# A change to a kernel

A Trainium2 kernel in raw Bass. Each change is traced through the code before it is run; then its result is given, and at the end why.

## The inputs

From the reference program:

~~~python
D_MODEL = 1024
BATCH = 1
SEQ = 256
DEPTH = 1
HEAD_DIM = 64
BLOCK_Q = 128
N_SB_HEADS = 4
DIL_PATTERNS = ((128, 1), (512, 4), (2048, 16))
N_DIL_GROUPS = len(DIL_PATTERNS)
N_DIL_HEADS = 4
N_FOX_HEADS = 4
N_DIFF_HEADS = 4
DIFF_QK_DIM = HEAD_DIM // 2
N_BRANCH = 4
BRANCH_WIDTH = 4 * HEAD_DIM
D_FF = 4 * D_MODEL
RMS_EPS = 1e-6
N_ALIBI = N_DIL_GROUPS * N_DIL_HEADS + N_DIFF_HEADS
SB_W = N_SB_HEADS * HEAD_DIM
DIL_W = N_DIL_GROUPS * N_DIL_HEADS * HEAD_DIM
FOX_W = N_FOX_HEADS * HEAD_DIM
DIFF_QK_W = N_DIFF_HEADS * 2 * DIFF_QK_DIM
DIFF_V_W = N_DIFF_HEADS * HEAD_DIM
GATE_W = N_BRANCH * D_MODEL
SPLIT_SIZES = (SB_W,) * 3 + (DIL_W,) * 3 + (FOX_W,) * 3 + (N_FOX_HEADS,) + (DIFF_QK_W, DIFF_QK_W, DIFF_V_W) + (GATE_W,)
D_IN = sum(SPLIT_SIZES)
SPLIT_OFFSETS = tuple(sum(SPLIT_SIZES[:i + 1]) for i in range(len(SPLIT_SIZES) - 1))
D_MIX = D_MODEL
ATTN_WIDTH = D_MIX // 2
CONV_WIDTH = D_MIX - ATTN_WIDTH
N_HEADS = 8
CONV_KERNEL = 31
MOBA_BLOCK = 256
def setup_inputs(seed=0):
    out = dict(first_inputs(seed))
    for name, value in second_inputs(seed + 1).items():
        if name != "x":
            out[name + "_2"] = value
    return out
def setup_inputs(seed=0):
    import zlib
    import numpy as np
    out = dict(_drawn_inputs(seed))
    spreads = {}
    factors = {'lambda_k1': 2.991,
     'lambda_q2': 5.798,
     'lambda_k2': 5.549,
     'norm1_g_2': 5.032,
     'glu_b_2': 5.659,
     'q_norm_g_2': 8.0,
     'k_norm_g_2': 8.0,
     'dw_b_2': 10.284,
     'conv_ln_g_2': 18.052,
     'conv_ln_b_2': 20.333,
     'norm2_g_2': 3.906}
    for name, (base, spread) in spreads.items():
        noise = np.random.default_rng([zlib.crc32(name.encode()), seed]).standard_normal(out[name].shape)
        drawn = base * np.exp(spread * noise) if base else spread * noise
        out[name] = __import__('jax').numpy.asarray(drawn.astype(out[name].dtype))
    for name, factor in factors.items():
        out[name] = (out[name] * factor).astype(out[name].dtype)
    return out
~~~

## The kernel

This version passes the check below. Parts that the changes do not touch are left out, as marked.

~~~python
import concourse.bass as bass
from concourse import mybir
from contextlib import ExitStack
F32 = mybir.dt.float32
F32R = mybir.dt.float32r
ALU = mybir.AluOpType
ACT = mybir.ActivationFunctionType
AX = mybir.AxisListType
D = 1024
S = 256
EPS = 1e-6
DFF1 = 4096
# ... lines 13 to 21 left out
CST = {}
def _layout():
# ... lines 24 to 30 stand in the diff
    n = 0
    for name, w in (("ident", 128), ("maskF", 256)):
# ... lines 33 to 43 left out
PAIRS = {0: [(0, "qk", 0, 0.125), (256, "qk", 2, 1.0)],
# ... lines 45 to 49 left out
         6: [(0, "qk", 16, 0.125), (256, "qk", 18, 1.0)],
         7: [(0, "v", 1024, None)],
# ... lines 52 to 58 stand in the diff
PLAIN = [(0, 0), (0, 1), (1, 0), (1, 1)]
def order1(c):
# ... lines 61 to 66 left out
def timetable1():
    bg = {s: [] for s in range(72)}
# ... lines 69 to 97 left out
    rank = {"wr": 0, "so": 0, "fq": 0, "nl": 0}
    for s in bg:
# ... lines 100 to 124 stand in the diff
        self.e = e
        self.had = {}
    def wait_ge(self, sem, v):
        if v > self.had.get(sem.num, 0):
            self.e.wait_ge(sem, v)
            self.had[sem.num] = v
# ... lines 131 to 137 stand in the diff
    N0, N1 = CST["_n0"], CST["_n1"]
    raw = sb("raw", [128, NRAW, 2048])
# ... lines 140 to 144 left out
    ys = sb("ys", [128, 2, D])
    par = sb("par", [128, NPAR])
    cst = sb("cst", [128, N0])
# ... lines 148 to 150 left out
    with ExitStack() as r2:
# ... lines 152 to 161 left out
        nlf = sb("nlf", [128, 2, 128], c=r1)
# ... lines 163 to 182 stand in the diff
        g2.close()
    b = [ctx.enter_context(nc.psum_tensor(f"b{i}", [128, 512], F32)) for i in range(3)]
    SS = ctx.enter_context(nc.psum_tensor("SS", [128, 1024], F32))
    TT = ctx.enter_context(nc.psum_tensor("TT", [128, 1024], F32))
    OO = ctx.enter_context(nc.psum_tensor("OO", [128, 512], F32))
    bank = {0: b[0][:], 1: b[1][:], 2: b[2][:], 3: SS[:, 0:512], 4: SS[:, 512:1024],
            5: TT[:, 0:512], 6: TT[:, 512:1024], 7: OO[:]}
# ... lines 190 to 197 stand in the diff
    s_ut, s_rt, s_cp = sem("s_uturn"), sem("s_rturn"), sem("s_convpe")
    s_az, s_at, s_ap, s_l1, s_l2 = sem("s_a_scores"), sem("s_a_turn"), sem("s_a_pv"), sem("s_ln1"), sem("s_ln2")
    s_hi, s_xh, s_ev, s_sq = sem("s_whi"), sem("s_xhi"), sem("s_evac"), sem("s_squares")
# ... lines 201 to 220 stand in the diff
        return par[:, o + i:o + i + n]
    ident = cst[:, 0:128]
# ... lines 223 to 238 left out
    unit_of = {}
    def group(i, *tag):
        unit_of[tag] = i
# ... lines 242 to 299 left out
    def done(*tag):
        return groups[tag] + 1
# ... lines 302 to 310 left out
    RS = {key: i for i, key in enumerate(["r1", "d0", "d1", "r2", "r3", "r4", "q0", "q1", "q2", "q3", "l0", "l1", "r5"])}
# ... lines 312 to 322 left out
    stat_s = [stat(2) for _ in range(8)]
# ... lines 324 to 329 left out
    gg = stat(8)
# ... lines 331 to 340 stand in the diff
    def qk_tile(i):
# ... lines 342 to 344 left out
    def rope_buf(i):
        rt = (PT2, S2)[i % 2].rearrange("p a b -> p (a b)")
        return rt[:, 0:512], rt[:, 512:1024]
# ... lines 348 to 363 left out
    zbank, tbank, obank = {}, {}, {}
    block = ctx.enter_context(nc.Block())
    @block.sync
    def _(e):
# ... lines 368 to 381 left out
        e.dma_start(cst[:, 128:N0], cst_d[:, 128:N0]).then_inc(d_cs1, 16)
        e.dma_start(cs1[:], cst_d[:, N0:N0 + N1]).then_inc(d_cs1, 16)
        at = unit_of["up", 1, 0, 0]
        for i in range(NRAW, nu):
            if i == at:
                w.wait_ge(s_mix, 4)
# ... lines 388 to 393 stand in the diff
            w.wait_ge(s_res, 12 + k + 1)
            e.dma_start(o_v[:, t, 512 * n:512 * n + 512], xr[:, t, 512 * n:512 * n + 512]).then_inc(d_out, 16)
        w.wait_ge(d_out, 64)
    @block.tensor
    def _(e):
        w = Gate(e)
        gone = {}
        def clear(bk):
            if bk in gone:
                w.wait_ge(*gone[bk])
        def turn4(dst, src, n=4):
            for k in range(n):
                ins = e.transpose(dst[:, 128 * k:128 * k + 128], src[:, 128 * k:128 * k + 128], ident)
            return ins
        def turn_x(key, src, n=4):
# ... lines 409 to 616 left out
        gone[0], gone[1] = (s_ev, 35), (s_ev, 36)
# ... lines 618 to 653 left out
        def up(name, j, src, hi, lo, first, tail=None):
# ... lines 655 to 675 left out
        gone[1] = (s_gm, 14)
        gone[2] = (s_gm, 15)
        for j in range(8):
# ... lines 679 to 682 left out
            for t in range(2):
                w.wait_ge(s_up, 2 * j + t + 1)
                turn_x(("H", j, t), ust[:, j % 2, t, :])
# ... lines 686 to 692 stand in the diff
        def rturn(i):
            w.wait_ge(s_ra, i + 1)
            clear(5)
# ... lines 696 to 717 stand in the diff
            clear(bk)
            p = 64 * (h % 2)
            Z, q, k = bank[bk], qk2T[p:p + 64, h // 2, :], qk2T[p:p + 64, 4 + h // 2, :]
            e.matmul(Z[:, 0:128], q[:, 0:128], k[:, 0:128], start=True, stop=True)
            e.matmul(Z[:, 128:384], q[:, 128:256], k, start=True, stop=True).then_inc(s_az, 1)
            gone[bk] = (s_ae, h + 1)
        def at(h):
            bk = tbank["a", h] = next_t()
            w.wait_ge(s_ae, h + 1)
            clear(bk)
            turn4(bank[bk], S2[:, h % 3, :], 3).then_inc(s_at, 1)
            gone[bk] = (s_ac, h + 1)
        def ap(h):
            w.wait_ge(s_ev, 36 + 10)
            w.wait_ge(s_ac, h + 1)
            clear(2)
            P, v = PT2[:, h % 2, :], V2[:, :, 64 * h:64 * h + 64]
            e.matmul(bank[2][:, 0:64], P[:, 0:128], v[:, 0, :], start=True, stop=True)
            e.matmul(bank[2][:, 64:128], P[:, 128:256], v[:, 0, :], start=True, stop=False)
            e.matmul(bank[2][:, 64:128], P[:, 256:384], v[:, 1, :], start=False, stop=True).then_inc(s_ap, 1)
            gone[2] = (s_aw, h + 1)
        def stages2(s):
            for name, i in BG2[s]:
                if name == "gt":
                    ut(i, 1)
                elif name == "ut":
# ... lines 744 to 757 stand in the diff
                w.wait_ge(s_xl, X["N2", t, ui] + 1)
                if ui == 0 and i == 0:
                    clear(t)
                elif ui == 0:
                    w.wait_ge(s_ev, 36 + 2 * (i - 1) + t + 1)
                product(("p2", i, ui, t), Ahi, Alo, 4 * ui, t, lambda c0, t=t: bank[t], ui == 0, ui == 1)
                if i == 0 and q == 0:
# ... lines 765 to 794 stand in the diff
                w.wait_ge(s_xl, X["Y", t, 1] + 1)
                product(("wo2", 1, n, t), Bhi, Blo, 4, t, lambda c0, bk=bk: bank[bk], False, True)
# ... lines 797 to 814 left out
    def _(e):
        w = Gate(e)
        n_own = [0]
        def own(ins):
            ins.then_inc(s_act, 1)
            n_own[0] += 1
            return n_own[0]
# ... lines 822 to 836 left out
        def x_hi(key, src=None):
            hi, lo, kc0, t, nk = xplace(key)
            ph, _ = split_view(hi, lo, kc0, t, nk)
            if src is None:
                w.wait_ge(s_xt, XT[key] + 1)
                src = bank[xbank[key]][:, 0:128 * nk].rearrange("p (k q) -> p k q", k=nk)
            e.copy(ph, src).then_inc(s_xh, 1)
# ... lines 844 to 894 left out
        def x(n):
# ... lines 896 to 898 left out
            if kind == "diff":
                for c in range(2):
                    P = Sb[:, n % 2, m * c:m * c + m]
                    ins = e.activation(P, P, ACT.Exp, bias=stat_m[i][:, c:c + 1], accum_out=stat_s[i][:, c:c + 1])
            else:
                P = Sb[:, n % 2, 0:128 * blocks_of(n)]
# ... lines 905 to 977 left out
        def out_proj(name, norm, o):
            for n in range(2):
                for t in range(2):
                    after(name, 0, n, t)
# ... lines 982 to 987 stand in the diff
                    if (t, n) != (0, 0):
# ... lines 989 to 1032 left out
                turn2(*PLAIN[k - 1])
        def evac2(i, t):
# ... lines 1035 to 1048 stand in the diff
            w.wait_ge(s_ut, t + 1)
            for k in range(4):
                ins = e.activation(ca[:, k, 128 * t:128 * t + 128], bank[tbank["u", 1, t]][:, 128 * k:128 * k + 128],
# ... lines 1052 to 1085 stand in the diff
            w.wait_ge(s_am, h + 1)
            w.wait_ge(s_at, h - 2)
            e.activation(P[:, 0:128], Z[:, 0:128], ACT.Exp, bias=nm[:, 0:1], accum_out=l[:, 0:1])
            e.activation(P[:, 128:384], Z[:, 128:384], ACT.Exp, bias=nm[:, 1:2], accum_out=l[:, 1:2]).then_inc(s_ae, 1)
        def ac(h):
# ... lines 1091 to 1110 stand in the diff
                if i == 0 and q == 0:
                    turn2(1, 1)
# ... lines 1113 to 1116 left out
                    evac2(i - 1, 1)
                if q == (2 if i == 0 else 3):
# ... lines 1119 to 1136 stand in the diff
            w.wait_ge(s_mm, done("g", j, 1, t))
            w.wait_ge(s_rs, RS["r5"] + 1)
            w.wait_ge(s_u2, 2 * (j - 1) + t + 1)
            e.activation(ys[:, t, 0:n], bank[1 + t][:, 0:n], ACT.Silu, scale=r5_[:, t:t + 1]).then_inc(s_sg, 1)
# ... lines 1141 to 1160 left out
    def _(e):
        w = Gate(e)
        n_own = [0]
        def own(ins):
            ins.then_inc(s_dve, 1)
            n_own[0] += 1
            return n_own[0]
# ... lines 1168 to 1182 left out
        def x_lo(key, src=None):
            hi, lo, kc0, t, nk = xplace(key)
            ph, pl = split_view(hi, lo, kc0, t, nk)
            if src is None:
                src = bank[xbank[key]][:, 0:128 * nk].rearrange("p (k q) -> p k q", k=nk)
            w.wait_ge(s_xh, X[key] + 1)
            e.tensor_tensor(pl, src, ph.bitcast(F32), ALU.subtract).then_inc(s_xl, 1)
# ... lines 1190 to 1194 left out
        def variance(key, v, src, count):
            e.tensor_scalar(v, src, 1.0 / count, EPS, ALU.mult, ALU.add).then_inc(s_var, 1)
# ... lines 1197 to 1232 left out
            e.tensor_tensor(Sb[:, h % 2, 0:384], bank[zbank["sb", h]][:, 0:384], c1("MB"), ALU.add).then_inc(s_sm, 1)
# ... lines 1234 to 1240 left out
            e.tensor_tensor(zm, zm, bank[tbank["sb", h]][:, 0:384], ALU.subtract).then_inc(s_su, 1)
# ... lines 1242 to 1244 left out
                ins = e.tensor_copy(ys[:, qb, 64 * h:64 * h + 64], bank[obank["sb", h]][:, 64 * qb:64 * qb + 64])
            ins.then_inc(s_so, 1)
        def z(n):
# ... lines 1248 to 1256 left out
            if kind == "dil":
                P = Sb[:, n % 2, 0:3 * m]
                for g in range(3):
                    ins = e.scalar_tensor_tensor(
                        out=P[:, m * g:m * g + m], in0=c1("DD", 384 * g + off, m), scalar=-SL_DIL[g][h],
                        in1=SS[:, m * g:m * g + m], op0=ALU.mult, op1=ALU.add)
            elif kind == "fox":
                w.wait_ge(s_fq, 1)
                P = Sb[:, n % 2, 0:m]
                ins = e.scalar_tensor_tensor(
                    out=P, in0=bank[zbank[n]][:, 0:m], scalar=cumq[:, 4 * qb + h:4 * qb + h + 1],
                    in1=maskF[:, 256 - m:256], op0=ALU.add, op1=ALU.add)
            else:
                P = Sb[:, n % 2, 0:2 * m]
                for c in range(2):
                    ins = e.scalar_tensor_tensor(
# ... lines 1273 to 1407 left out
        def out_proj(name, norm, base, gain):
            for n in range(2):
                for t in range(2):
                    before(name, 0, n, t)
                    if name == "wo" and (n, t) == (0, 0):
                        gated(*last)
# ... lines 1414 to 1419 stand in the diff
                    w.wait_ge(s_mm, done(name, 1, n, t))
# ... lines 1421 to 1432 left out
        def tables():
            w.wait_ge(d_par2, 16)
            for qk in range(2):
                g = par2[:, 1024 + 64 * qk:1088 + 64 * qk]
                for t in range(2):
# ... lines 1438 to 1440 left out
                    ins = e.tensor_tensor(RT2[:, o + 32:o + 64], par2[:, 1312 + 64 * t:1344 + 64 * t], g[:, 0:32],
                                          ALU.mult)
            ins.then_inc(s_rr, 1)
        for j in range(8):
            for q, (ui, t) in enumerate(FIRST if j == 0 else PLAIN):
                before("up", j, ui, t)
                if j == 0 and q == 0:
                    gained(("N1", 1, 1), pcol("g_mlp", 4, 4))
# ... lines 1449 to 1457 stand in the diff
            for t in range(2):
                if j >= 2:
                    w.wait_ge(s_mm, done("dn", j - 2, 1, 1))
# ... lines 1461 to 1488 left out
        def r0(i):
            w1, w2 = rope_buf(i)
            w.wait_ge(s_rq, i + 1)
            k = own(e.tensor_reduce(rp8[i], w1.rearrange("p (h d) -> p h d", h=8), AX.X, ALU.add))
            w.wait_ge(s_dve, k)
            variance(f"q{i}", rpv[i], rp8[i], 64)
# ... lines 1495 to 1501 stand in the diff
            sA = RT2[:, of:of + 32].unsqueeze(1).broadcast_to([128, 8, 32])
            sB = RT2[:, of + 32:of + 64].unsqueeze(1).broadcast_to([128, 8, 32])
            w.wait_ge(s_rs, RS[f"q{i}"] + 1)
            k = own(e.tensor_tensor(o3_, o3_, rpr[i].unsqueeze(2).broadcast_to([128, 8, 64]), ALU.mult))
            w.wait_ge(s_dve, k)
# ... lines 1507 to 1553 stand in the diff
            nm = stat_m[h]
            w.wait_ge(s_az, h + 1)
            k = own(e.tensor_tensor(Zd, Zd, maskF[:, 128:256].unsqueeze(1).broadcast_to([128, 2, 128]), ALU.add))
# ... lines 1557 to 1573 stand in the diff
                    r0(i)
                elif name == "r1":
                    r1(i)
                elif name == "ug":
# ... lines 1578 to 1589 stand in the diff
                if i == 0 and q == 0:
                    turn2(1, 1)
# ... lines 1592 to 1615 stand in the diff
        def gate_up(j, t):
            n = 128 * HC2[j]
            w.wait_ge(s_mm, done("u", j, 1, t))
            w.wait_ge(s_sg, 2 * j + t + 1)
            w.wait_ge(s_rs, RS["r5"] + 1)
# ... lines 1621 to 1650 left out
    def _(e):
# ... lines 1652 to 1654 left out
        def root(key, r, v, n):
            w.wait_ge(s_var, RS[key] + 1)
            e.tensor_tensor(r, v, mhalf[:, 0:n], ALU.pow).then_inc(s_rs, 1)
# ... lines 1658 to 1660 left out
        for hf in range(2):
            for n in (1, 2):
                for t in range(2):
                    mx = ys[:, t, 512 * hf:512 * hf + 512]
                    sg = gates[:, t, 1024 * n + 512 * hf:1024 * n + 512 * hf + 512]
                    w.wait_ge(s_gm, 8 * hf + 2 * n + t + 1)
                    if n == 2:
                        w.wait_ge(s_pm, 4 * hf + t + 1)
# ... lines 1669 to 1675 stand in the diff
                xs = xr[:, t, 512 * n:512 * n + 512]
                w.wait_ge(s_sq, SQ["N2", t, n] + 1)
                w.wait_ge(s_xt, XT["N2", t, n] + 1)
# ... lines 1679 to 1697 stand in the diff
def _constants():
    import numpy as np
    q = np.arange(128)
    ident = np.eye(128, dtype=np.float32)
    tri = np.where(q[None, :] <= q[:, None], 0.0, NEG).astype(np.float32)
    maskF = np.concatenate([np.zeros((128, 128), np.float32), tri], axis=1)
    DDs = []
    for window, dil in ((128, 1), (512, 4), (2048, 16), (10 ** 9, 1)):
        blocks = []
        for qo, ko in ((0, 0), (128, 0), (128, 128)):
            dist = (q[:, None] + qo) - (q[None, :] + ko)
            ok = (dist >= 0) & (dist % dil == 0) & (dist <= window)
            blocks.append(np.where(ok, dist, 1e30).astype(np.float32))
        DDs.append(np.concatenate(blocks, axis=1))
    kk, qq = q[:, None], q[None, :]
    strict = np.where(kk < qq, 0.0, NEG).astype(np.float32)
    MB = np.concatenate([strict, np.zeros((128, 128), np.float32), strict], axis=1)
    UO = np.concatenate([(kk <= qq).astype(np.float32), np.ones((128, 128), np.float32)], axis=1)
    LG = (kk >= qq).astype(np.float32)
    return np.ascontiguousarray(np.concatenate([ident, maskF] + DDs + [MB, UO, LG], axis=1), dtype=np.float32)
def _rope():
# ... lines 1719 to 1722 left out
    cos, sin = np.cos(ang).astype(np.float32), np.sin(ang).astype(np.float32)
    c = np.concatenate([cos, cos], axis=1)
# ... lines 1725 to 1730 stand in the diff
    from concourse.bass_utils import run_bass_kernel_spmd
    a = {k: np.asarray(v) for k, v in inputs.items()}
    col = lambda v, n: v.reshape(n, 128).T
    row = lambda v: np.broadcast_to(v.reshape(1, -1), (128, v.size))
    dw = a["dw_w_2"][0].reshape(31, 4, 128).transpose(2, 1, 0).reshape(128, 124)
    par = np.concatenate([
# ... lines 1737 to 1750 stand in the diff
    for name, v in arrays.items():
        v = np.ascontiguousarray(v)
        ins["in_" + name] = v
        args.append(nc.dram_tensor("in_" + name, v.shape, mybir.dt.from_np(v.dtype), kind="ExternalInput").ap())
    args.append(nc.dram_tensor("out_0", (S, D), F32, kind="ExternalOutput").ap())
# ... lines 1756 to 1758 left out
~~~

## The check

Each version is built for the chip and then run in the instruction-level simulator with its race detector on. The run must end, and the outputs must be finite and agree with the reference within bounds. A version can fail by a data race, a semaphore race, a deadlock, NaN or inf, wrong values, a read of memory that it has not written, or a refusal by the build. The simulator fills memory that was never written with NaN and refuses most reads of bytes that still belong to an earlier tile.

## Change 1, to the kernel above

~~~diff
--- before.py
+++ after.py
@@ -24,7 +24,7 @@
     n = 0
     for name, w in (("g_mix", 8), ("g_mlp", 8), ("g_fin", 8), ("g_n1", 8), ("g_n2", 8), ("glu_b", 8),
                     ("dw_w", 124), ("dw_b", 4), ("ln_g", 4), ("ln_b", 4), ("b_f", 4), ("lam", 128),
-                    ("g_diff", 64)):
+                    ("g_diff", 64), ("dwb_ph", 4)):
         PAR[name] = (n, w)
         n += w
     PAR["_n"] = n
@@ -52,7 +52,7 @@
          8: [(0, "qk", 20, 32 ** -0.5), (256, "qk", 22, 1.0)],
          9: [(0, "v", 1280, None)]}
 QP = [(c, col, dst, sc) for c in range(10) for col, kind, dst, sc in PAIRS[c] if kind == "qk"]
-CH2 = [(2048, 512), (0, 512), (512, 512), (1536, 512), (1024, 512)]
+CH2 = [(2048, 512), (1536, 512), (0, 512), (512, 512), (1024, 512)]
 HC2 = [4, 4, 4, 4, 4, 2]
 W_ACC = {(0, 0): 3, (1, 0): 4, (0, 1): 7, (1, 1): 0}
 FIRST = [(0, 0), (1, 0), (0, 1), (1, 1)]
@@ -100,25 +100,20 @@
         bg[s].sort(key=lambda x: rank.get(x[0], 1))
     return bg
 def timetable2():
-    bg = {s: [] for s in range(40)}
+    bg = {s: [] for s in range(24)}
     bg[2] += [("gt", 0)]
     bg[3] += [("gs", 0)]
     bg[4] += [("gt", 1)]
     bg[5] += [("gs", 1)]
-    for i, a in enumerate((7, 8, 12, 13)):
+    bg[7] += [("ut", 0)]
+    bg[8] += [("ut", 1), ("ug", 0)]
+    bg[9] += [("ug", 1)]
+    for i, a in enumerate((11, 12, 15, 16)):
         bg[a].append(("r0", i))
         bg[a + 2].append(("r1", i))
-        bg[a + (4 if i < 3 else 5)].append(("r2", i))
-    bg[15].insert(0, ("ut", 0))
-    bg[16].insert(0, ("ut", 1))
-    bg[16].append(("ug", 0))
-    bg[17].insert(0, ("ug", 1))
-    for m in range(16):
-        bg[18 + m].append(("cv", m))
-    for h in range(8):
-        a = 18 + 2 * (h // 2)
-        for k, name in enumerate(("az", "am", "at", "ac", "ap", "aw")):
-            bg[a + k].append((name, h))
+        bg[a + 4].append(("r2", i))
+    for s in range(10, 21):
+        bg[s].append(("cv", 2))
     return bg
 class Gate:
     def __init__(self, e):
@@ -131,7 +126,7 @@
 def program(nc, *args):
     with ExitStack() as ctx:
         build(nc, ctx, *args)
-def build(nc, ctx, x_d, w_in, w_br, w_out, w_up, w_dn, w_in2, w_out2, w_g2, w_u2, w_d2, par_d, par2_d, cst_d, out_d):
+def build(nc, ctx, x_d, w_in, w_br, w_out, w_up, w_dn, w_in2, w_out2, w_g2, w_u2, w_d2, par_d, par2_d, cst_d, tw_d, out_d):
     def sb(name, shape, dt=F32, c=ctx):
         return c.enter_context(nc.sbuf_tensor(name, shape, dt))
     NPAR = PAR["_n"]
@@ -163,20 +158,23 @@
         nsq = sb("nsq", [128, 256], c=r1)
         r1.close()
         r3 = ExitStack()
-        hhi = sb("hhi", [128, 2, 4, S], F32R, c=r3)
-        hlo = sb("hlo", [128, 2, 4, S], F32R, c=r3)
+        r4 = ExitStack()
+        hhi = sb("hhi", [128, 2, 4, S], F32R, c=r4)
+        hlo = sb("hlo", [128, 2, 4, S], F32R, c=r4)
+        r4.close()
+        tw = sb("tw", [128, 3, 2048], c=r3)
+        odd = sb("odd", [128, 2, 144], c=r3)
         ust = sb("ust", [128, 2, 2, 512], c=r3)
         V2 = sb("V2", [128, 2, 512], c=r3)
         tg = sb("tg", [128, 2, 512], c=r3)
-        cv = sb("cv", [128, 6, S], c=r3)
-        dg = sb("dg", [128, 6, 128], c=r3)
         rope = sb("rope", [128, 2, 256], c=r3)
         r3.close()
         gap.close()
         g2 = ExitStack()
         qk2T = sb("qk2T", [128, 8, S], c=g2)
         par2 = sb("par2", [128, 1024 + 128 + 256], c=g2)
-        ch = sb("ch", [128, 4, 288], c=g2)
+        ch = sb("ch", [128, 2, 288], c=g2)
+        hp = sb("hp", [128, 4, 144], c=g2)
         ca = sb("ca", [128, 4, S], c=g2)
         PT2 = sb("PT2", [128, 2, 512], c=g2)
         S2 = sb("S2", [128, 3, 384], c=g2)
@@ -190,8 +188,8 @@
     def sem(name):
         return ctx.enter_context(nc.semaphore(name))
     d_raw = [sem(f"d_raw{i}") for i in range(NRAW)]
-    d_x0, d_x1, d_par, d_cst, d_cs1, d_par2, d_out = [
-        sem(n) for n in ("d_x0", "d_x1", "d_par", "d_cst", "d_cs1", "d_par2", "d_out")]
+    d_x0, d_x1, d_par, d_cst, d_cs1, d_par2, d_tw, d_tw3, d_hp, d_out = [
+        sem(n) for n in ("d_x0", "d_x1", "d_par", "d_cst", "d_cs1", "d_par2", "d_tw", "d_tw3", "d_hp", "d_out")]
     s_mm, s_xt, s_tp = sem("s_mm"), sem("s_xt"), sem("s_tp")
     s_sz, s_sc, s_spv = sem("s_sb_scores"), sem("s_sb_sums"), sem("s_sb_pv")
     s_z, s_zd, s_t, s_o, s_fc = sem("s_scores"), sem("s_scores_half"), sem("s_pturn"), sem("s_pv"), sem("s_fsum")
@@ -201,20 +199,19 @@
     s_lx, s_tpa, s_sl, s_sx = sem("s_lamexp"), sem("s_pair_act"), sem("s_sb_ln"), sem("s_sb_exp")
     s_e, s_pc, s_fl, s_sig, s_up = sem("s_exp"), sem("s_pcopy"), sem("s_fln"), sem("s_sigmoid"), sem("s_relu2")
     s_gs, s_rq, s_q2, s_ae, s_ac = sem("s_glusig"), sem("s_rsq"), sem("s_qk2"), sem("s_a_exp"), sem("s_a_copy")
-    s_cm, s_cf, s_ln, s_sg, s_u2 = sem("s_convmul"), sem("s_convfin"), sem("s_lnsilu"), sem("s_silu"), sem("s_gateup")
+    s_aw, s_cf, s_ln, s_sg, s_u2 = sem("s_a_write"), sem("s_convfin"), sem("s_lnsilu"), sem("s_silu"), sem("s_gateup")
     s_act = sem("s_act_step")
     s_lo, s_xg, s_xl, s_var, s_lam = sem("s_wlo"), sem("s_xgain"), sem("s_xlo"), sem("s_var"), sem("s_lam")
     s_f, s_tpd, s_sm, s_ss, s_su, s_so = [
         sem(n) for n in ("s_flogit", "s_pair_dve", "s_sb_mask", "s_sb_soft", "s_sb_sub", "s_sb_out")]
     s_zf, s_m, s_cb, s_w, s_fm, s_fq, s_nl = [
         sem(n) for n in ("s_bias", "s_max", "s_combine", "s_write", "s_fmin", "s_fcum", "s_nlf")]
-    s_dn, s_gm, s_mix, s_res, s_dg, s_rr, s_r1 = [
-        sem(n) for n in ("s_diffnorm", "s_gated", "s_mixed", "s_resid", "s_diag", "s_ropetab", "s_roped")]
-    s_ug, s_rv, s_am, s_aw, s_ca, s_lv = [
-        sem(n) for n in ("s_glu", "s_r4", "s_a_max", "s_a_write", "s_convdve", "s_lnnorm")]
+    s_dn, s_gm, s_mix, s_res, s_rr, s_ra = [
+        sem(n) for n in ("s_diffnorm", "s_gated", "s_mixed", "s_resid", "s_ropetab", "s_roped")]
+    s_ug, s_rv, s_am, s_al, s_ca, s_lv = [
+        sem(n) for n in ("s_glu", "s_r4", "s_a_max", "s_a_recip", "s_convdve", "s_lnnorm")]
     s_dve = sem("s_dve_step")
-    s_rs, s_pm, s_pg, s_pad, s_ra, s_pa = [
-        sem(n) for n in ("s_rsqrt", "s_mixadd", "s_gfin", "s_pad", "s_ropeadd", "s_convadd")]
+    s_rs, s_pm, s_pg, s_pad = [sem(n) for n in ("s_rsqrt", "s_mixadd", "s_gfin", "s_pad")]
     s_pool = sem("s_pool_step")
     def pcol(name, i=0, n=1):
         o, w = PAR[name]
@@ -331,10 +328,11 @@
     rp8, rpv, rpr = [stat(8) for _ in range(4)], [stat(8) for _ in range(4)], [stat(8) for _ in range(4)]
     bs, mv, lnv, lnr = [[stat(n) for _ in range(2)] for n in (6, 2, 1, 1)]
     RT, RT2 = rope[:, 0, :], rope[:, 1, :]
-    diag = [V2[:, i // 4, 128 * (i % 4):128 * (i % 4) + 128] for i in range(8)] + [dg[:, i, :] for i in range(6)]
-    apart = [j for j in range(31) if j % 3 == 2 or j >= 27]
-    on_pe = [(3, j) for j in range(31)] + [(2, j) for j in apart]
-    muls = [(j, k) for j in range(31) for k in (1, 2) if j and j not in apart]
+    NT, NSH = 4, 16
+    cph = ca[:, 2:4, :].rearrange("p k t -> p (k t)").rearrange("p (i u) -> p i u", i=NT)
+    cdv = ust[:, 1, 0, :].rearrange("p (k t) -> p k t", k=2)
+    co = ust[:, 0, :, :].rearrange("p a b -> p (a b)").rearrange("p (k t) -> p k t", k=4)
+    NBK = {0: 1, 1: 2}
     BG1, BG2 = timetable1(), timetable2()
     x_v = x_d.rearrange("(t p) d -> p t d", p=128)
     o_v = out_d.rearrange("(t p) d -> p t d", p=128)
@@ -388,6 +386,10 @@
                 w.wait_ge(s_pm, 8)
                 w.wait_ge(s_xl, X["M", 1, 1] + 1)
                 e.dma_start(par2[:], par2_d).then_inc(d_par2, 16)
+            if i == unit_of["p2", 3, 0, 0]:
+                w.wait_ge(s_mm, done("dn", 7, 1, 1))
+                for q in range(3):
+                    e.dma_start(tw[:, q, :], tw_d[:, 2048 * q:2048 * q + 2048]).then_inc(d_tw, 16)
             load(i)
         for k in range(4):
             t, n = k // 2, k % 2
@@ -686,7 +688,7 @@
         down("dn", 7, "H", True, lambda k: k and turn_res("N2", *((0, 0), (0, 1), (1, 0))[k - 1]))
         def ut(i, c):
             bk = tbank["u", c, i] = next_t()
-            w.wait_ge(s_ev, 36 + (6 if c == 0 else 0) + i + 1)
+            w.wait_ge(s_ev, 36 + (2 if c == 0 else 0) + i + 1)
             clear(bk)
             turn4(bank[bk], ys[:, i, 512 * c:512 * c + 512]).then_inc(s_ut, 1)
             gone[bk] = (s_gs, i + 1) if c else (s_ug, i + 1)
@@ -696,22 +698,21 @@
             turn4(bank[5], rope_buf(i)[0]).then_inc(s_rt, 1)
             gone[5] = (s_q2, i + 1)
         def conv(m):
+            i = m // 4
             if m == 0:
+                w.wait_ge(s_pad, 1)
                 w.wait_ge(s_ug, 2)
-                w.wait_ge(s_pad, 1)
-                w.wait_ge(s_dg, 14)
+                w.wait_ge(d_hp, 64)
+                w.wait_ge(d_tw, 48)
                 clear(7)
-            for jt in range(4 * m, min(4 * m + 4, len(on_pe))):
-                k, jj = on_pe[jt]
-                if jt < len(diag):
-                    tap = diag[jt]
-                else:
-                    tap = dg[:, (jt - len(diag)) % 6, :]
-                    w.wait_ge(s_dg, jt + 1)
-                o = bank[7][:, 0:256] if k == 3 else bank[7][:, 256:512]
-                e.matmul(o, tap, ch[:, k, jj:jj + 256], start=(k, jj) in ((3, 0), (2, 2)),
-                         stop=jj == 30).then_inc(s_cp, 1)
-            gone[7] = (s_cf, 2)
+            if m == 12:
+                w.wait_ge(d_tw3, 16)
+            for j in range(4 * (m % 4), 4 * (m % 4) + 4):
+                ins = e.matmul(bank[7][:, 128 * i:128 * i + 128], tw[:, i % 3, 128 * j:128 * j + 128],
+                               hp[:, i, j:j + 128], start=j == 0, stop=j == NSH - 1)
+            if m % 4 == 3:
+                ins.then_inc(s_cp, 1)
+                gone[7] = (s_cf, NT)
         def az(h):
             bk = zbank["a", h] = 3 + h % 2
             w.wait_ge(s_q2, 4)
@@ -744,14 +745,6 @@
                     ut(i, 0)
                 elif name == "r2":
                     rturn(i)
-                elif name == "cv":
-                    conv(i)
-                elif name == "az":
-                    az(i)
-                elif name == "at":
-                    at(i)
-                elif name == "ap":
-                    ap(i)
         gone[0], gone[1] = gone[W_ACC[1, 1]], (s_up, 15)
         for i in range(5):
             for q, (ui, t) in enumerate(FIRST if i == 0 else PLAIN):
@@ -765,30 +758,50 @@
                     turn_res("N2", 1, 1)
                 stages2(4 * i + q)
         gone[0], gone[1] = (s_ev, 45), (s_ev, 46)
-        for s in range(20, 34):
-            stages2(s)
+        stages2(20)
+        for k in range(9):
+            if k < 8:
+                az(k)
+            if k < 6:
+                conv(2 * k)
+            if k:
+                at(k - 1)
+            if k < 6:
+                conv(2 * k + 1)
+            if k:
+                ap(k - 1)
         for t in range(2):
             key = ("Y", t, 0)
             xbank[key] = next_t()
             w.wait_ge(s_aw, 8)
             turn_x(key, ys[:, t, 0:512])
-        for t in range(2):
+        for m in range(12, 16):
+            conv(m)
+        def ln_turn(p):
+            bk = NBK[p]
+            clear(bk)
             w.wait_ge(s_ca, 2)
-            w.wait_ge(s_cf, 2)
-            clear(t)
-            for k in range(4):
-                ins = e.transpose(bank[t][:, 128 * k:128 * k + 128], ca[:, k, 128 * t:128 * t + 128], ident)
+            for k in range(2):
+                e.transpose(bank[bk][:, 128 * k:128 * k + 128], cdv[:, k, 128 * p:128 * p + 128], ident)
+            w.wait_ge(s_cf, NT)
+            for i in range(NT):
+                q = 64 * (p ^ (i % 2))
+                ins = e.transpose(bank[bk][:, 256 + 64 * i:320 + 64 * i], cph[q:q + 64, i, :], ident[q:q + 64, q:q + 64])
             ins.then_inc(s_l1, 1)
-        for t in range(2):
-            w.wait_ge(s_lv, t + 1)
-            turn4(bank[t], ys[:, t, 512:1024]).then_inc(s_l2, 1)
-            gone[t] = (s_ln, t + 1)
+        def ln_back(p):
+            w.wait_ge(s_lv, p + 1)
+            turn4(bank[NBK[p]], ys[:, p, 512:1024]).then_inc(s_l2, 1)
+            gone[NBK[p]] = (s_ln, p + 1)
         for n in range(2):
             for t in range(2):
                 bk = W_ACC[t, n]
                 w.wait_ge(s_xl, X["Y", t, 0] + 1)
                 clear(bk)
                 product(("wo2", 0, n, t), Bhi, Blo, 0, t, lambda c0, bk=bk: bank[bk], True, False)
+                if n == 0:
+                    ln_turn(t)
+        for p in range(2):
+            ln_back(p)
         for t in range(2):
             for n in range(2):
                 bk = W_ACC[t, n]
@@ -982,6 +995,8 @@
                     if name == "wo" and (n, t) == (1, 0):
                         x_hi(("M", 0, 1))
                         x_hi(("M", 1, 1))
+            if name == "wo2":
+                ln_silu()
             for t in range(2):
                 for n in range(2):
                     after(name, 1, n, t)
@@ -1035,14 +1050,11 @@
             w.wait_ge(s_mm, done("p2", i, 1, t))
             w.wait_ge(s_rv, 1)
             r = r4_[:, t:t + 1]
-            if i in (0, 3):
+            if i in (0, 1):
                 o = ys[:, t, 512:1024] if i == 0 else ys[:, t, 0:512]
-            elif i in (1, 2):
-                o = ust[:, 0, t, :]
-                if i == 2:
-                    w.wait_ge(s_ra, t + 1)
+            elif i in (2, 3):
+                o = ust[:, i - 2, t, :]
             else:
-                w.wait_ge(s_cp, 8)
                 o = V2[:, t, :]
             e.mul(o, bank[t], r).then_inc(s_ev, 1)
         def gs(t):
@@ -1052,34 +1064,24 @@
                                    ACT.Sigmoid, bias=pcol("glu_b", 4 + k))
             ins.then_inc(s_gs, 1)
         def r0(i):
-            w.wait_ge(s_ev, 36 + 2 + i + 1)
+            w.wait_ge(s_ev, 36 + 4 + i + 1)
             w.wait_ge(s_rt, i - 1)
-            e.activation(rope_buf(i)[0], ust[:, 0, i % 2, :], ACT.Square).then_inc(s_rq, 1)
+            e.activation(rope_buf(i)[0], ust[:, i // 2, i % 2, :], ACT.Square).then_inc(s_rq, 1)
         def r2(i):
             qk, t = i // 2, i % 2
             w.wait_ge(s_rt, i + 1)
             e.mul(qk2T[:, 4 * qk:4 * qk + 4, 128 * t:128 * t + 128], bank[5].rearrange("p (k q) -> p k q", k=4),
                   0.125 if qk == 0 else 1.0).then_inc(s_q2, 1)
-        n_mul = [0]
-        def conv(m):
-            if m == 0:
-                w.wait_ge(s_ug, 2)
-                w.wait_ge(s_pad, 1)
-            for j in range(2 * m, min(2 * m + 2, 31)):
-                for k in (1, 2):
-                    src = ch[:, k, j:j + 256]
-                    wc = pcol("dw_w", 31 * k + j)
-                    if j == 0:
-                        e.activation(ca[:, k, :], src, ACT.Identity, bias=pcol("dw_b", k), scale=wc).then_inc(s_cm, 1)
-                    elif j not in apart:
-                        i = n_mul[0]
-                        w.wait_ge(s_pa, i - 4)
-                        e.mul(cv[:, i % 5, :], src, wc).then_inc(s_cm, 1)
-                        n_mul[0] += 1
-            if m == 11:
-                w.wait_ge(s_cp, len(on_pe))
-                e.activation(ca[:, 3, :], bank[7][:, 0:256], ACT.Identity, bias=pcol("dw_b", 3)).then_inc(s_cf, 1)
-                e.copy(ch[:, 3, 0:256], bank[7][:, 256:512]).then_inc(s_cf, 1)
+        def conv_end(i):
+            w.wait_ge(s_cp, i + 1)
+            e.activation(cph[:, i, :], bank[7][:, 128 * i:128 * i + 128], ACT.Identity,
+                         bias=pcol("dwb_ph", i)).then_inc(s_cf, 1)
+        def phases():
+            w.wait_ge(s_pad, 1)
+            w.wait_ge(s_ug, 2)
+            for k in range(2):
+                e.dma_start(hp[64:128, 2 * k, 0:143], odd[0:64, k, 0:143]).then_inc(d_hp, 16)
+                e.dma_start(hp[0:64, 2 * k + 1, 0:143], odd[64:128, k, 0:143]).then_inc(d_hp, 16)
         def am(h):
             Z, P = bank[zbank["a", h]], S2[:, h % 3, :]
             nm, l = stat_m[h], stat_s[h]
@@ -1091,20 +1093,22 @@
             w.wait_ge(s_at, h + 1)
             w.wait_ge(s_ap, h - 1)
             e.copy(PT2[:, h % 2, 0:384], bank[tbank["a", h]][:, 0:384]).then_inc(s_ac, 1)
+        def aw(h):
+            w.wait_ge(s_ap, h + 1)
+            w.wait_ge(s_al, h + 1)
+            w.wait_ge(s_ut, 4)
+            e.mul(ys[:, 0, 64 * h:64 * h + 64], bank[2][:, 0:64], stat_s[h][:, 0:1])
+            e.mul(ys[:, 1, 64 * h:64 * h + 64], bank[2][:, 64:128], stat_s[h][:, 1:2]).then_inc(s_aw, 1)
         def stages2(s):
             for name, i in BG2[s]:
                 if name == "gs":
                     gs(i)
+                elif name == "ug" and i == 1:
+                    phases()
                 elif name == "r0":
                     r0(i)
                 elif name == "r2":
                     r2(i)
-                elif name == "cv":
-                    conv(i)
-                elif name == "am":
-                    am(i)
-                elif name == "ac":
-                    ac(i)
         for i in range(5):
             for q, (ui, t) in enumerate(plain_order(i == 0)):
                 after("p2", i, ui, t)
@@ -1119,18 +1123,33 @@
                     evac2(i, 0)
                 stages2(4 * i + q)
         evac2(4, 1)
-        for s in range(20, 34):
-            stages2(s)
+        stages2(20)
+        for k in range(9):
+            if k < 8:
+                am(k)
+            if k in (4, 6):
+                conv_end(k // 2 - 2)
+            if k == 5:
+                w.wait_ge(s_cp, 1)
+                e.dma_start(tw[:, 0, :], tw_d[:, 3 * 2048:4 * 2048]).then_inc(d_tw3, 16)
+            if k:
+                ac(k - 1)
+                aw(k - 1)
+        conv_end(2)
         x_hi(("Y", 0, 0))
         x_hi(("Y", 1, 0))
-        for t in range(2):
-            w.wait_ge(s_l2, t + 1)
-            for k in range(4):
-                ins = e.activation(ch[:, k, 128 * t:128 * t + 128], bank[t][:, 128 * k:128 * k + 128], ACT.Silu,
-                                   bias=pcol("ln_b", k), scale=pcol("ln_g", k))
-            ins.then_inc(s_ln, 1)
-            w.wait_ge(s_ln, t + 1)
-            x_hi(("Y", t, 1), ch[:, :, 128 * t:128 * t + 128])
+        conv_end(3)
+        def ln_silu():
+            for p in range(2):
+                w.wait_ge(s_l2, p + 1)
+                for k in range(4):
+                    ins = e.activation(co[:, k, :].rearrange("p (u r) -> p r u", r=2)[:, p, :],
+                                       bank[NBK[p]][:, 128 * k:128 * k + 128], ACT.Silu, bias=pcol("ln_b", k),
+                                       scale=pcol("ln_g", k))
+                ins.then_inc(s_ln, 1)
+            w.wait_ge(s_ln, 2)
+            for t in range(2):
+                x_hi(("Y", t, 1), co[:, :, 128 * t:128 * t + 128])
         out_proj("wo2", "N3", o5)
         def silu(j, t):
             n = 128 * HC2[j]
@@ -1414,6 +1433,11 @@
                     if name == "wo" and (n, t) == (1, 0):
                         x_lo(("M", 0, 1))
                         x_lo(("M", 1, 1))
+                    if name == "wo2" and (n, t) == (1, 0):
+                        ln()
+            if name == "wo2":
+                for t in range(2):
+                    x_lo(("Y", t, 1), co[:, :, 128 * t:128 * t + 128])
             for t in range(2):
                 for n in range(2):
                     before(name, 1, n, t)
@@ -1449,9 +1473,6 @@
                     stats("r2", o2, SQ["N1", 1, 1] + 1)
             if j == 2:
                 tables()
-            if 3 <= j < 7:
-                for i in range(8 * (j - 3), min(8 * (j - 3) + 8, len(diag))):
-                    e.tensor_scalar(diag[i], ident, pcol("dw_w", 93 + i), None, ALU.mult).then_inc(s_dg, 1)
             if j:
                 for n, t in PLAIN:
                     before("dn", j - 1, n, t)
@@ -1495,7 +1516,7 @@
         def r1(i):
             qk, t = i // 2, i % 2
             w1, w2 = rope_buf(i)
-            o3_ = ust[:, 0, t, :].rearrange("p (h d) -> p h d", h=8)
+            o3_ = ust[:, qk, t, :].rearrange("p (h d) -> p h d", h=8)
             w13, w23 = w1.rearrange("p (h d) -> p h d", h=8), w2.rearrange("p (h d) -> p h d", h=8)
             of = (qk * 2 + t) * 64
             cA = RT[:, of:of + 64].unsqueeze(1).broadcast_to([128, 8, 64])
@@ -1507,47 +1528,49 @@
             w.wait_ge(s_rr, 1)
             e.tensor_tensor(w13, o3_, cA, ALU.mult)
             e.tensor_tensor(w23[:, :, 0:32], o3_[:, :, 32:64], sA, ALU.mult)
-            e.tensor_tensor(w23[:, :, 32:64], o3_[:, :, 0:32], sB, ALU.mult).then_inc(s_r1, 1)
+            k = own(e.tensor_tensor(w23[:, :, 32:64], o3_[:, :, 0:32], sB, ALU.mult))
+            w.wait_ge(s_dve, k)
+            e.tensor_tensor(w1, w1, w2, ALU.add).then_inc(s_ra, 1)
         def ug(t):
             w.wait_ge(s_ut, 2 + t + 1)
             w.wait_ge(s_gs, t + 1)
             w.wait_ge(s_pad, 1)
-            for k in range(4):
-                ins = e.scalar_tensor_tensor(
-                    out=ch[:, k, 30 + 128 * t:158 + 128 * t], in0=bank[tbank["u", 0, t]][:, 128 * k:128 * k + 128],
+            src = bank[tbank["u", 0, t]]
+            for k in range(2):
+                e.scalar_tensor_tensor(
+                    out=ch[:, k, 30 + 128 * t:158 + 128 * t], in0=src[:, 128 * k:128 * k + 128],
                     scalar=pcol("glu_b", k), in1=ca[:, k, 128 * t:128 * t + 128], op0=ALU.add, op1=ALU.mult)
+            u0 = 15 + 64 * t
+            for k in range(2):
+                a = src[:, 256 + 128 * k:384 + 128 * k].rearrange("p (u r) -> p r u", r=2)
+                g = ca[:, 2 + k, 128 * t:128 * t + 128].rearrange("p (u r) -> p r u", r=2)
+                bias = pcol("glu_b", 2 + k)
+                for i, p in ((2 * k, 0), (2 * k + 1, 64)):
+                    e.scalar_tensor_tensor(
+                        out=hp[p:p + 64, i, u0:u0 + 64], in0=a[p:p + 64, 0, :], scalar=bias[p:p + 64, :],
+                        in1=g[p:p + 64, 0, :], op0=ALU.add, op1=ALU.mult)
+                ins = e.scalar_tensor_tensor(out=odd[:, k, u0:u0 + 64], in0=a[:, 1, :], scalar=bias, in1=g[:, 1, :],
+                                             op0=ALU.add, op1=ALU.mult)
             ins.then_inc(s_ug, 1)
-        part = cv[:, 5, :]
-        k_part = [0]
-        def conv(m):
-            for j in range(2 * m, min(2 * m + 2, 31)):
-                x0, x1_ = ch[:, 0, j:j + 256], ch[:, 1, j:j + 256]
+        n_tap = [0]
+        k_tap = [0, 0]
+        def conv(n):
+            for i in range(n_tap[0], min(n_tap[0] + n, 62)):
+                j, k = i // 2, i % 2
+                x = ch[:, k, j:j + 256]
+                tap = pcol("dw_w", 31 * k + j)
+                w.wait_ge(s_dve, k_tap[k])
                 if j == 0:
                     w.wait_ge(s_ug, 2)
-                    k = own(e.tensor_scalar(ca[:, 0, :], x0, pcol("dw_w", 0), pcol("dw_b", 0), ALU.mult, ALU.add))
+                    k_tap[k] = own(e.tensor_scalar(ca[:, k, :], x, tap, pcol("dw_b", k), ALU.mult, ALU.add))
+                elif j < 30:
+                    k_tap[k] = own(e.scalar_tensor_tensor(out=ca[:, k, :], in0=x, scalar=tap, in1=ca[:, k, :],
+                                                          op0=ALU.mult, op1=ALU.add))
                 else:
-                    w.wait_ge(s_dve, k_part[0])
-                    k = own(e.scalar_tensor_tensor(out=ca[:, 0, :], in0=x0, scalar=pcol("dw_w", j), in1=ca[:, 0, :],
-                                                   op0=ALU.mult, op1=ALU.add))
-                if j == 2:
-                    k = own(e.tensor_scalar(part, x1_, pcol("dw_w", 31 + j), None, ALU.mult))
-                elif j in apart:
-                    w.wait_ge(s_dve, k_part[0])
-                    k = own(e.scalar_tensor_tensor(out=part, in0=x1_, scalar=pcol("dw_w", 31 + j), in1=part,
-                                                   op0=ALU.mult, op1=ALU.add))
-                k_part[0] = k
-                for jt in range(2 * j, min(2 * j + 2, len(on_pe))):
-                    if jt >= len(diag):
-                        k_, jj = on_pe[jt]
-                        q = (jt - len(diag)) % 6
-                        w.wait_ge(s_cp, jt - 6 + 1)
-                        e.tensor_scalar(dg[:, q, :], ident, pcol("dw_w", 31 * k_ + jj), None, ALU.mult).then_inc(s_dg, 1)
-        def conv_end():
-            w.wait_ge(s_dve, k_part[0])
-            w.wait_ge(s_pa, len(muls))
-            e.tensor_tensor(ca[:, 1, :], ca[:, 1, :], part, ALU.add).then_inc(s_ca, 1)
-            w.wait_ge(s_cf, 2)
-            e.tensor_tensor(ca[:, 2, :], ca[:, 2, :], ch[:, 3, 0:256], ALU.add).then_inc(s_ca, 1)
+                    ev = lambda a: a.rearrange("p (u r) -> p r u", r=2)
+                    e.scalar_tensor_tensor(out=cdv[:, k, :].rearrange("p (r u) -> p r u", r=2), in0=ev(x), scalar=tap,
+                                           in1=ev(ca[:, k, :]), op0=ALU.mult, op1=ALU.add).then_inc(s_ca, 1)
+            n_tap[0] += n
         def am(h):
             Z = bank[zbank["a", h]]
             Zd = Z.rearrange("p (a b) -> p a b", a=2)[:, :, 0:128]
@@ -1557,17 +1580,9 @@
             w.wait_ge(s_dve, k)
             e.tensor_reduce(nm[:, 0:1], Z[:, 0:128], AX.X, ALU.max, negate=True)
             e.tensor_reduce(nm[:, 1:2], Z[:, 128:384], AX.X, ALU.max, negate=True).then_inc(s_am, 1)
-        k_al = {}
         def at(h):
             w.wait_ge(s_ae, h + 1)
-            k_al[h] = own(e.reciprocal(stat_s[h], stat_s[h]))
-        def aw(h):
-            o = bank[2][:, 0:128].rearrange("p (a d) -> p a d", a=2)
-            w.wait_ge(s_ap, h + 1)
-            w.wait_ge(s_dve, k_al[h])
-            w.wait_ge(s_ut, 4)
-            e.tensor_tensor(ys[:, :, 64 * h:64 * h + 64], o, stat_s[h].unsqueeze(2).broadcast_to([128, 2, 64]),
-                            ALU.mult).then_inc(s_aw, 1)
+            e.reciprocal(stat_s[h], stat_s[h]).then_inc(s_al, 1)
         def stages2(s):
             for name, i in BG2[s]:
                 if name == "r0":
@@ -1578,12 +1593,6 @@
                     ug(i)
                 elif name == "cv":
                     conv(i)
-                elif name == "am":
-                    am(i)
-                elif name == "at":
-                    at(i)
-                elif name == "aw":
-                    aw(i)
         for i in range(5):
             for q, (ui, t) in enumerate(FIRST if i == 0 else PLAIN):
                 before("p2", i, ui, t)
@@ -1592,24 +1601,27 @@
                     k_x = stats2()
                 stages2(4 * i + q)
         before("wo2", 0, 0, 0)
-        for s in range(20, 34):
-            stages2(s)
-        conv_end()
+        stages2(20)
+        for k in range(9):
+            if k < 8:
+                am(k)
+            conv(5)
+            if k:
+                at(k - 1)
         x_lo(("Y", 0, 0))
         x_lo(("Y", 1, 0))
-        k_mv = []
-        for t in range(2):
-            w.wait_ge(s_l1, t + 1)
-            k = own(e.bn_stats(bs[t], bank[t]))
-            w.wait_ge(s_dve, k)
-            k = own(e.bn_aggr(mv[t], bs[t]))
-            w.wait_ge(s_dve, k)
-            variance(f"l{t}", lnv[t], mv[t][:, 1:2], 1)
-        for t in range(2):
-            w.wait_ge(s_rs, RS[f"l{t}"] + 1)
-            e.tensor_scalar(ys[:, t, 512:1024], bank[t], mv[t][:, 0:1], lnr[t], ALU.subtract, ALU.mult).then_inc(s_lv, 1)
-        for t in range(2):
-            x_lo(("Y", t, 1), ch[:, :, 128 * t:128 * t + 128])
+        def ln():
+            for p in range(2):
+                w.wait_ge(s_l1, p + 1)
+                k = own(e.bn_stats(bs[p], bank[NBK[p]]))
+                w.wait_ge(s_dve, k)
+                k = own(e.bn_aggr(mv[p], bs[p]))
+                w.wait_ge(s_dve, k)
+                variance(f"l{p}", lnv[p], mv[p][:, 1:2], 1)
+            for p in range(2):
+                w.wait_ge(s_rs, RS[f"l{p}"] + 1)
+                e.tensor_scalar(ys[:, p, 512:1024], bank[NBK[p]], mv[p][:, 0:1], lnr[p], ALU.subtract,
+                                ALU.mult).then_inc(s_lv, 1)
         ends.pop(groups["wo2", 0, 0, 0] - 1, None)
         w.wait_ge(s_dve, k_x)
         out_proj("wo2", "N3", 8, "g_n2")
@@ -1669,7 +1681,9 @@
                     e.tensor_tensor(mx, mx, sg, ALU.add).then_inc(s_pm, 1)
         root("r2", r2_, smx["r2"][1], 2)
         w.wait_ge(s_mix, 4)
-        e.memset(ch[:, :, 0:30], 0.0).then_inc(s_pad, 1)
+        e.memset(ch[:, :, 0:30], 0.0)
+        e.memset(odd[:, :, 0:15], 0.0)
+        e.memset(hp[:, :, 0:15], 0.0).then_inc(s_pad, 1)
         w.wait_ge(d_par2, 16)
         for t in range(2):
             for n in range(2):
@@ -1679,19 +1693,8 @@
                 e.tensor_tensor(xs, xs, par2[:, 512 * n:512 * n + 512], ALU.mult).then_inc(s_pg, 1)
         root("r3", r3_, smx["r3"][1], 2)
         root("r4", smx["r4"][2], smx["r4"][1], 2)
-        def rope_add(i):
-            w1, w2 = rope_buf(i)
-            w.wait_ge(s_r1, i + 1)
-            e.tensor_tensor(w1, w1, w2, ALU.add).then_inc(s_ra, 1)
-        for i in (0, 2):
+        for i in range(4):
             root(f"q{i}", rpr[i], rpv[i], 8)
-            root(f"q{i + 1}", rpr[i + 1], rpv[i + 1], 8)
-            rope_add(i)
-            rope_add(i + 1)
-        for i, (j, k) in enumerate(muls):
-            w.wait_ge(s_cm, 2 + i + 1)
-            w.wait_ge(s_pa, i)
-            e.tensor_tensor(ca[:, k, :], ca[:, k, :], cv[:, i % 5, :], ALU.add).then_inc(s_pa, 1)
         for t in range(2):
             root(f"l{t}", lnr[t], lnv[t], 1)
         root("r5", r5_, smx["r5"][1], 2)
@@ -1725,6 +1728,23 @@
     s = np.concatenate([-sin, sin], axis=1)
     lay = lambda a: a.reshape(2, 128, 64).transpose(1, 0, 2).reshape(128, 128)
     return lay(c), lay(s)
+def _phases(v):
+    import numpy as np
+    c = v[:, 256:].reshape(-1, 4, 64)
+    return np.concatenate([c, c], axis=2).transpose(0, 2, 1)
+def _shifts(dw):
+    import numpy as np
+    c = dw[:, 256:].reshape(31, 4, 64)
+    m = np.zeros((2, 64, 4, 16, 2, 64), np.float32)
+    ch = np.arange(64)
+    for i in range(4):
+        for s in range(16):
+            for r in range(2):
+                for p in range(2):
+                    if 0 <= 2 * s + r - p <= 30:
+                        a, b = (r, p) if i % 2 == 0 else (1 - r, 1 - p)
+                        m[a, ch, i, s, b, ch] = c[2 * s + r - p, i]
+    return m.reshape(128, 4 * 16 * 128)
 def kernel(**inputs):
     import numpy as np
     import concourse.bacc as bacc
@@ -1737,14 +1757,15 @@
         col(a["mix_norm_g"], 8), col(a["mlp_norm_g"], 8), col(a["final_norm_g"], 8), col(a["norm1_g_2"], 8),
         col(a["norm2_g_2"], 8), col(a["glu_b_2"], 8), dw, col(a["dw_b_2"], 4), col(a["conv_ln_g_2"], 4),
         col(a["conv_ln_b_2"], 4), row(a["b_forget"]), row(a["lambda_q1"]), row(a["lambda_q2"]),
-        row(a["lambda_k1"]), row(a["lambda_k2"]), row(a["diff_norm_g"])], axis=1)
+        row(a["lambda_k1"]), row(a["lambda_k2"]), row(a["diff_norm_g"]),
+        _phases(a["dw_b_2"][0, None])[0]], axis=1)
     cosT, sinT = _rope()
     par2 = np.concatenate([row(a["final_norm_g"]), row(a["q_norm_g_2"]), row(a["k_norm_g_2"]), cosT, sinT], axis=1)
     arrays = {
         "x": a["x"][0], "w_in": a["w_in"][0], "w_br": a["w_branch"][0].reshape(1024, 1024), "w_out": a["w_out"][0],
         "w_up": a["w_up"][0], "w_dn": a["w_down"][0], "w_in2": a["w_in_2"][0], "w_out2": a["w_out_2"][0],
         "w_g2": a["w_gate_2"][0], "w_u2": a["w_up_2"][0], "w_d2": a["w_down_2"][0],
-        "par": par, "par2": par2, "cst": _constants(),
+        "par": par, "par2": par2, "cst": _constants(), "tw": _shifts(a["dw_w_2"][0]),
     }
     nc = bacc.Bacc("TRN2", target_bir_lowering=False, num_devices=1)
     args, ins = [], {}
~~~

### Trace

1. Hunks in order.
- `PAR` gains `dwb_ph` (4 columns). `CH2` becomes 2048, 1536, 0, 512, 1024. `timetable2` is re-slotted to 24 slots.
- `hhi`/`hlo` move to `r4`, and `tw`, `odd` lie over them. `cv`, `dg` go. `ch` shrinks to 2 planes and `hp` [128,4,144] is new.
- Semaphores `d_tw`, `d_tw3`, `d_hp`, `s_al` are new. `s_cm`, `s_dg`, `s_r1`, `s_pa` go.
- SP loads three `tw` slots. PE `conv` becomes 4 groups of 16 matmuls in bank 7, and the layer norm uses banks 1 and 2 by phase.
- ACT gains `conv_end`, `phases`, `aw`, `ln_silu`. DVE gains a new `ug`, `conv`, `ln` and the rope add. Pool pads three buffers.
- The host builds `_phases` and `_shifts`.

2. Space. `r3` before: 16384+8192+4096+4096+6144+3072+2048 = 44032. After: 24576+1152+8192+4096+4096+2048 = 44160. `ch`+`hp` = 2304+2304 = 4608, the old `ch`. `par` adds 16 bytes. Growth is 144 bytes at most; the total cannot be formed.

3. Does `tw` overwrite live `hhi`/`hlo`? SP runs `w.wait_ge(s_mm, done("dn", 7, 1, 1))`, the last `dn` product that reads them, and only then the three DMAs. Units before `p2` 3 are already queued, so `dn` 7 does not depend on this wait. Three increments give 48, which `w.wait_ge(d_tw, 48)` asks for. The Pool pad of `odd` lies at bytes 24576 to 25728, past `hlo`'s end at 16384. It waits `s_mix` 4; the first-layer tensors of `r1` at that offset are left out.

4. Evacuation order. `evac2`: i=0 goes to `ys[512:]`, i=1 (column 1536) to `ys[0:512]`, i=2, 3 to `ust[0]`, `ust[1]`, i=4 to `V2`. `ut(i,0)` waits 36+2+i+1 = 39, 40, the i=1 evacuations. `r0(0)` waits 41 and `r0(2)` waits 43, which are i=2 and i=3. Slots 11, 12, 15, 16 match the pattern of q=3 and the next q=0. All counts agree.

5. Rope. DVE's new add follows `w.wait_ge(s_dve, k)` and raises `s_ra`, so `rturn` still has its producer. `r0(2)` rewrites buffer 0 after `s_rt` 1. In slot 15 `r2(0)` precedes `r0(2)` on ACT, so `s_q2` 1 arrives for bank 5. Pool's roots stay in `RS` order.

6. Phase buffers. `ug(t)` writes `hp` columns 15+64t to 79+64t, so the last is 142. The pad fills 0 to 14. The final matmul j=15 reads 15:143, and the DMA copies 0:143: all written. Partition starts are 0 and 64, with input, gate and bias on the same partitions, legal. `phases` waits `s_pad` and `s_ug` 2. Four DMAs give `d_hp` 64, equal to PE's wait. `ug(1)` needs `gs(1)` (slot 5) and `s_ut` 4 (slot 8), neither behind ACT's block at slot 9. No cycle appears.

7. Arithmetic. Output 2u+p with tap j reads padded index 2u+p+j = 2(u+s)+r, so j = 2s+r−p, as in `_shifts`. For odd i both row and column halves are exchanged, matching `hp[64:128]` holding the even phase there. `ln_turn` takes `q = 64 * (p ^ (i % 2))`, the same exchange. Channels 256+64i land at bank columns 256+64i. `co` re-interleaves with `"p (u r) -> p r u"`. The bias is doubled over both halves. The numbers hold, given `dw_w_2[0]` of shape (31, 512), which the input lines do not print.

8. DVE taps. Slots 10 to 20 give 22 and nine trips of 5 give 45, so 67 ≥ 62 and `min(..., 62)` stops it. j=30 writes `cdv` in `ust[:,1,0]`; its last reader was `r1(2)` on DVE at slot 17, and its ACT reader preceded that through `s_rq`. Each tap waits `k_tap[k]`. `s_ca` reaches 2.

9. `tw` slot 0 reload. ACT waits `s_cp` 1, raised after m=3, the last read of `tw[:,0]` by group 0. Group 3 (m=12) waits `d_tw3` 16. ACT reaches k=5 without needing m=12. Closed.

10. Bank 7. Does `conv_end(0)` at k=4 read columns 0:128 while PE writes group 2 (m=8, 9, columns 256:384)? ACT waits only `s_cp` 1. PE's `conv(8)` follows `az(4)` with no wait on `s_cf`. Nothing orders the two in one bank and the same quadrants. The Trainium skill, in the PSUM page, says such a pair collides on silicon even at disjoint columns. The bytes are disjoint: 128i to 128i+127. Each `start` clears bits only, not earlier data, and each group closes before the next opens, so values are intact. This is a bank hazard, not a byte overlap; whether the detector reports it is not shown by the printed lines.

11. The same question in `ln_turn`: transposes from rows 0:64 and 64:128 alternate into one bank. The PSUM page warns that different row tiles in one bank × quadrant collide. The columns are again disjoint, so the standing is the same as in step 10.

12. Attention loop. PE `ap(k-1)` needs `s_ac` k and `s_aw` k−1; ACT issues `ac(k-1)`, then `aw(k-1)`, with `aw(k-2)` one trip earlier. `at(k-1)` needs `s_ae` k from the earlier `am(k-1)`. `aw` waits `s_al`, raised by DVE's reciprocal in the same trip. `conv_end(1)` at k=6 needs m=7 (PE k=3). `conv_end(2)` needs m=11 (PE k=5). `aw` writes `ys` after `s_ut` 4. No deadlock.

13. `cph` overlays `ca[:,2:4]`, last read by DVE's `ug`. `conv_end` waits `s_cp`, and PE waited `s_ug` 2 first. `co` overlays `ust[:,0]`, whose readers finished before `s_lv`, `s_l2`.

14. Layer norm. `ln_turn(0)` and `ln_turn(1)` follow the two n=0 products. DVE's `ln()` comes at (1,0), after those products' weights, so `s_l1` 2 is reachable. ACT runs `conv_end(3)` before `out_proj`, so `s_cf` 4 arrives. Banks 1, 2 are cleared by `(s_ev, 46)` and `(s_aw, 8)`. `x_hi`/`x_lo` keep the order Y00, Y10, Y01, Y11. `ln_back` precedes the second-half products.

15. Weighing. No byte-level fault, cycle or arithmetic error was found. The riskiest new byte access is the reload of `tw[:, 0, :]`, closed by `w.wait_ge(s_cp, 1)` and `w.wait_ge(d_tw3, 16)`. The remaining danger is the bank sharing of steps 10 and 11, which would appear as a bank conflict if the check looks by bank; with disjoint bytes the forecast leans to a pass.

Verdict before the run: it passes the check (chance of passing: 66 in 100).

### Result

The version failed with a data race.

~~~text
PsumBankConflict: PSUM bank conflict (core 0): Activation READ(OO) and the earlier PE WRITE(OO) both use PSUM bank 7, partitions 0-31, and nothing orders them: the earlier instruction is PE instruction #2570 and engine Activation is only synchronized with PE instructions through #2559.
Prior Instruction I-3410 :  PE Matmult out=[dt.float32@OO_set+256:[[512, 128], [1, 128]]] in=[dt.float32@hp_set+295:[[576, 128], [1, 128]], dt.float32@tw_set+4992:[[6144, 128], [1, 128]]] start_tensor_calc=False stop_tensor_calc=False tile_size=(128, 128) tile_position=(0, 0) 
Current Instruction I-5377 : ACT Activation wait:S[s_convpe]>=1 out=[dt.float32@ca_set+512:[[1024, 128], [1, 128]]] in=[dt.float32@OO_set:[[512, 128], [1, 128]], dt.float32@par_set+380:[[384, 128], [1, 1]], 1, 0] func=ActivationFunctionType.Identity  update:S[s_convfin]++1
~~~

## Trying a fix

Step 10 found this. The PE write `OO_set+256`, fed by `hp_set+295` and `tw_set+4992`, is group 2, j=7, in `conv(9)`; the Activation read waiting `s_convpe` 1 is `conv_end(0)`. Groups must alternate with evacuations. Step 11's mixed row tiles share banks likewise and are mended.

~~~diff
--- before.py
+++ after.py
@@ -708,4 +708,6 @@
             if m == 12:
                 w.wait_ge(d_tw3, 16)
+            if m % 4 == 0:
+                w.wait_ge(s_cf, i)
             for j in range(4 * (m % 4), 4 * (m % 4) + 4):
                 ins = e.matmul(bank[7][:, 128 * i:128 * i + 128], tw[:, i % 3, 128 * j:128 * j + 128],
@@ -787,5 +789,6 @@
             for i in range(NT):
                 q = 64 * (p ^ (i % 2))
-                ins = e.transpose(bank[bk][:, 256 + 64 * i:320 + 64 * i], cph[q:q + 64, i, :], ident[q:q + 64, q:q + 64])
+                ins = e.matmul(bank[bk][:, 256 + 64 * i:320 + 64 * i], cph[:, i, :], ident[:, q:q + 64],
+                               start=True, stop=True)
             ins.then_inc(s_l1, 1)
         def ln_back(p):
@@ -1128,6 +1131,6 @@
             if k < 8:
                 am(k)
-            if k in (4, 6):
-                conv_end(k // 2 - 2)
+            if k in (2, 4):
+                conv_end(k // 2 - 1)
             if k == 5:
                 w.wait_ge(s_cp, 1)
~~~

Group i now starts only after `s_cf` i, and `conv_end` follows `am(2)` and `am(4)`, whose `az` precedes the waiting `conv(4)` and `conv(8)`; `conv_end(2)` precedes `conv(12)`, so no cycle arises. The full-height matmul selects the same 64 rows through `ident`, after `s_cf` 4. No space or count changes. A second fault hidden behind the first remains the chief risk. Chance of passing: 80 in 100.

The patched version passed the check.

The run confirms that the bank 7 accesses are now ordered; the patched version was not run on a chip. The waits on `s_cf` cure the fault and give up filling one group while another drains. "Groups must alternate with evacuations" is too strong: running all four `conv_end` calls after the attention loop, behind `w.wait_ge(s_cp, NT)`, would also order them (not run). No run tested the `ln_turn` matmul alone, so it is not proven needed.

## Why change 1 failed

The deciding rule is in both the message and the PSUM page of the Trainium skill: two engines need an order per bank and quadrant, whatever the columns. Before the change ACT's `conv` read bank 7 only after `w.wait_ge(s_cp, len(on_pe))`, once all the convolution's matmuls were done. A chip is exposed too: the page measured collisions and wrong read data even at disjoint columns when the accesses overlap in time (not run here).

The trace in hindsight. Step 10 found the exact pair, trips and missing order, and gave the bank rule. Its close, "a bank hazard, not a byte overlap", left open what the detector reports. The error is step 15, which turned it into "with disjoint bytes the forecast leans to a pass". That forecast rests on a detector that looks at bytes only, and the message shows that it looks by bank and partitions.

Step 10 also left out a second pair. In the failing version `conv_end(2)` follows `aw(7)` on ACT, while PE's `conv(12)` onward needs, by the printed lines, only `s_aw` 8 and `d_tw3` 16, so nothing there orders these either (not run alone; `turn_x` and `next_t` are left out). The patched version orders them: `conv(12)` waits for `s_cf` 3. In the failing version `conv_end(1)` was safe: `am(6)` follows `az(6)`, which PE issues after `conv(11)`, and `conv(12)` comes after a wait for `s_aw` 8.

Step 11's row-tile hazard is real by the PSUM page; whether this checker reports it was not run. The patched version lacks it, since its `e.matmul` with `cph[:, i, :]` and `ident[:, q:q + 64]` uses all 128 rows.

Step 1 is wrong that `odd` lies over `hhi` and `hlo`: by the sizes of steps 2 and 3 only `tw` does, and `odd` starts past their end. This has no part in the failure.

To carry over. When one PSUM bank is filled in several groups and drained group by group on another engine, check that each drain is ordered against the next groups' matmuls by bank and quadrant; disjoint columns do not excuse a missing wait.
